# A change to a kernel

A Trainium2 kernel in Tile for eight cores. Each change is traced through the code before it is run; then its result is given, and at the end why.

## The inputs

From the reference program:

~~~python
D_MODEL = 1024
BATCH = 1
SEQ = 2048
DEPTH = 1
N_MEM = 256
GRID_W = 64
HEAD_DIM = 128
D_MIX = 2 * D_MODEL
A_WIDTH = D_MIX // 2
A_HEADS = A_WIDTH // HEAD_DIM
A_KV_HEADS = A_HEADS // 4
A_GROUP = A_HEADS // A_KV_HEADS
A_KV_WIDTH = A_KV_HEADS * HEAD_DIM
Q_BLOCK = 128
ROPE_AXIS_DIM = HEAD_DIM // 2
ROPE_THETA = 10000.0
B_WIDTH = D_MIX // 4
B_HEADS = B_WIDTH // HEAD_DIM
B_QKV_WIDTH = 3 * B_WIDTH
N_DIR = 2
CONV_K = 5
CHUNK = 64
M_WIDTH = D_MIX // 4
M_HEADS = M_WIDTH // HEAD_DIM
IN_WIDTHS = (A_WIDTH, A_KV_WIDTH, A_KV_WIDTH, B_QKV_WIDTH, N_DIR * B_HEADS, N_DIR * B_HEADS, M_WIDTH, D_MIX)
IN_WIDTH = A_WIDTH + 2 * A_KV_WIDTH + B_QKV_WIDTH + 2 * N_DIR * B_HEADS + M_WIDTH + D_MIX
EPS = 1e-6
kernel_name = "hybrid_parallel_axialgqa_gdeltanet_memxattn"
_drawn_inputs = setup_float32
def setup_float32(seed: int = 0) -> dict:
    key = jax.random.key(0)
    ks = jax.random.split(key, 16)
    f32 = jnp.float32
    nrm = lambda k, shp: jax.random.normal(k, shp, f32)
    dt = jnp.exp(jax.random.uniform(ks[8], (DEPTH, N_DIR, B_HEADS), f32, np.log(1e-3), np.log(1e-1)))
    return {
        "x": nrm(ks[0], (BATCH, SEQ, D_MODEL)),
        "mem": nrm(ks[1], (BATCH, N_MEM, D_MODEL)),
        "norm_pre_w": 1.0 + 0.02 * nrm(ks[2], (DEPTH, D_MODEL)),
        "w_in": nrm(ks[3], (DEPTH, D_MODEL, IN_WIDTH)) * D_MODEL ** -0.5,
        "q_norm_w": 1.0 + 0.02 * nrm(ks[4], (DEPTH, HEAD_DIM)),
        "k_norm_w": 1.0 + 0.02 * nrm(ks[5], (DEPTH, HEAD_DIM)),
        "conv_w": nrm(ks[6], (DEPTH, CONV_K, B_QKV_WIDTH)) * CONV_K ** -0.5,
        "a_log": jnp.log(jax.random.uniform(ks[7], (DEPTH, N_DIR, B_HEADS), f32, 1.0, 16.0)),
        "dt_bias": dt + jnp.log(-jnp.expm1(-dt)),
        "delta_norm_w": 1.0 + 0.02 * nrm(ks[9], (DEPTH, HEAD_DIM)),
        "mem_norm_w": 1.0 + 0.02 * nrm(ks[10], (DEPTH, D_MODEL)),
        "w_mem_kv": nrm(ks[11], (DEPTH, D_MODEL, 2 * M_WIDTH)) * D_MODEL ** -0.5,
        "w_out": nrm(ks[12], (DEPTH, D_MIX, D_MODEL)) * D_MIX ** -0.5,
        "norm_post_w": 1.0 + 0.02 * nrm(ks[13], (DEPTH, D_MODEL)),
    }
def setup_float32(seed=0):
    import zlib
    import numpy as np
    out = dict(_drawn_inputs(seed))
    spreads = {}
    factors = {'q_norm_w': 8.0,
     'k_norm_w': 8.0,
     'delta_norm_w': 3.708,
     'mem_norm_w': 8.0,
     'norm_post_w': 3.878}
    for name, (base, spread) in spreads.items():
        noise = np.random.default_rng([zlib.crc32(name.encode()), seed]).standard_normal(out[name].shape)
        drawn = base * np.exp(spread * noise) if base else spread * noise
        out[name] = __import__('jax').numpy.asarray(drawn.astype(out[name].dtype))
    for name, factor in factors.items():
        out[name] = (out[name] * factor).astype(out[name].dtype)
    return out
def setup_inputs():
    return {k: jnp.asarray(v).astype(jnp.bfloat16) for k, v in setup_float32(0).items()}
~~~

## The kernel

This version passes the check below.

~~~python
import math
import ml_dtypes
import numpy as np
import concourse.bass as bass
from concourse import mybir
BF = mybir.dt.bfloat16
F32 = mybir.dt.float32
U16 = mybir.dt.uint16
ACT = mybir.ActivationFunctionType
ALU = mybir.AluOpType
AX = mybir.AxisListType
PSUM = bass.MemoryType.PSUM
GROUP = [list(range(8))]
S = 2048
D = 1024
TOK = 256
NT = 16
EPS = 1e-6
ALL = ("core_a", "core_b", "hbm")
C_MNEG, C_ID, C_BD, C_M5, C_M5T, C_M6T, C_INC = (128 * i for i in range(7))
C_IST = 896
C_MST = 928
C_ROT = 1088
C_SEL = 1216
C_D = 1232
C_W = 1234
def input_shard_spec():
    return {
        "x": (None, ALL, None),
        "w_mem_kv": (None, None, ALL),
        "a_log": (None, "hbm", ("core_a", "core_b")),
        "dt_bias": (None, "hbm", ("core_a", "core_b")),
    }
def _dir_table():
    tab = np.zeros((2, 128, C_W), np.float32)
    r = np.arange(128)
    for d in range(2):
        t = tab[d]
        row, col = r[:, None], r[None, :]
        before = (row < col) if d == 0 else (row > col)
        upto = before | (row == col)
        t[:, C_MNEG : C_MNEG + 128] = np.where(upto, 0.0, -30000.0)
        t[:, C_ID : C_ID + 128] = np.eye(128)
        t[:, C_BD : C_BD + 128] = (row // 32) == (col // 32)
        after = (row > col) if d == 0 else (row < col)
        def lev(l):
            return after & ((row >> l) != (col >> l)) & ((row >> (l + 1)) == (col >> (l + 1)))
        t[:, C_M5 : C_M5 + 128] = lev(5)
        t[:, C_M5T : C_M5T + 128] = lev(5).T
        t[:, C_M6T : C_M6T + 128] = lev(6).T
        t[:, C_INC : C_INC + 128] = upto
        for p in range(128):
            t[p, C_IST + p % 32] = 1.0
        for l in range(5):
            m = lev(l)[:32, :32]
            t[:, C_MST + 32 * l : C_MST + 32 * (l + 1)] = np.tile(m, (4, 1))
        for i in range(128):
            q = (i % 64) // 32
            if q == 0:
                t[i + 32, C_ROT + i] = -1.0
            else:
                t[i - 32, C_ROT + i] = 1.0
        for p in range(64):
            t[p, C_SEL + p // 4] = 1.0
        t[:, C_D] = d
        t[:, C_D + 1] = 1 - d
    return tab.reshape(256, C_W).astype(ml_dtypes.bfloat16)
def _rope_table():
    inv = 10000.0 ** (-np.arange(0, 64, 2, dtype=np.float64) / 64)
    tok = np.arange(S)
    ang = np.zeros((128, S))
    for d in range(128):
        pos = tok // 64 if d < 64 else tok % 64
        ang[d] = pos * inv[d % 32]
    out = np.zeros((8, 128, 2, TOK), np.float32)
    for c in range(8):
        a = ang[:, c * TOK : (c + 1) * TOK]
        out[c, :, 0] = np.cos(a)
        out[c, :, 1] = np.sin(a)
    return out.reshape(1024, 2 * TOK)
def kernel(tc, ins, outs):
    nc = tc.nc
    out = outs[0]
    pe, ve, sc, gp, sy = nc.tensor, nc.vector, nc.scalar, nc.gpsimd, nc.sync
    lowp = nc.allow_low_precision(reason="bf16 operands, fp32 accumulation")
    lowp.__enter__()
    x, mem, w_in = ins["x"], ins["mem"], ins["w_in"]
    dirt = nc.inline_tensor(_dir_table(), name="dirtab")
    ropet = nc.inline_tensor(_rope_table(), name="ropetab")
    pid_s = sy.partition_id()
    dir_a = sc.partition_id() % 2
    import contextlib
    es = contextlib.ExitStack()
    P = es.enter_context(tc.tile_pool(name="main", bufs=1))
    W = es.enter_context(tc.tile_pool(name="wts", bufs=5))
    T2 = es.enter_context(tc.tile_pool(name="tmp2", bufs=2))
    T1 = es.enter_context(tc.tile_pool(name="tmp1", bufs=1))
    PS = es.enter_context(tc.tile_pool(name="ps", bufs=2, space=PSUM))
    PT1 = es.enter_context(tc.tile_pool(name="pt1", bufs=1, space=PSUM))
    PD = es.enter_context(tc.tile_pool(name="pd", bufs=2, space=PSUM))
    def behind(inst, others):
        for o in others:
            tc.add_manual_dep(
                inst.ins, o.ins.name, mybir.DependencyInfo(mybir.DependencyClass.NoSync, mybir.DependencyReason.DATA), reason="activation table order"
            )
        return inst
    early_ln, silus, late_ln, sends, mids, soft = [], [], [], [], [], []
    def acc(name="s"):
        return PS.tile([128, 1024], F32, name=name, tag="s")
    def after(inst, other):
        tc.add_manual_dep(inst.ins, other.ins.name, mybir.DependencyInfo(mybir.DependencyClass.Sync, mybir.DependencyReason.DATA), reason="load behind exchange")
    def wload(col, tick=None):
        t = W.tile([128, 8, 512], BF, name="w", tag="w")
        ld = sy.dma_start(out=t[:], in_=w_in[0].rearrange("(k p) c -> p k c", p=128)[:, :, col : col + 512])
        if tick is not None:
            after(ld, tick)
        return t
    sc.preload_act_table_set("natural_log_exp_and_others")
    xt = P.tile([128, 2, D], BF, name="xt", tag="xt4")
    for t in range(2):
        sy.dma_start(out=xt[:, t, :], in_=x[0, t * 128 : (t + 1) * 128, :])
    cb = P.tile([128, C_W], BF, name="cb")
    sy.dma_start(out=cb[:], in_=dirt[bass.ds((pid_s % 2) * 128, 128), :])
    vec = P.tile([128, 64], BF, name="vec")
    V_PRE, V_MEM, V_Q, V_K, V_DN, V_AL, V_DT, V_CW = 0, 8, 16, 17, 18, 19, 20, 24
    sc.dma_start(out=vec[:, V_PRE : V_PRE + 8], in_=ins["norm_pre_w"][0].rearrange("(k p) -> p k", p=128))
    wab = P.tile([128, 8, 16], BF, name="wab")
    sc.dma_start(out=wab[:], in_=w_in[0].rearrange("(k p) c -> p k c", p=128)[:, :, 3072:3088])
    wq_b = wload(1536)
    sy.dma_start(out=vec[:, V_MEM : V_MEM + 8], in_=ins["mem_norm_w"][0].rearrange("(k p) -> p k", p=128))
    for nm, c in (("q_norm_w", V_Q), ("k_norm_w", V_K), ("delta_norm_w", V_DN)):
        sy.dma_start(out=vec[:, c : c + 1], in_=ins[nm][0].rearrange("(p o) -> p o", o=1))
    sy.dma_start(out=vec[:, V_AL : V_AL + 1], in_=ins["a_log"][0].to_broadcast([128, 1]))
    sy.dma_start(out=vec[:, V_DT : V_DT + 1], in_=ins["dt_bias"][0].to_broadcast([128, 1]))
    wk_b = wload(2048)
    memt = P.tile([128, 2, D], BF, name="memt", tag="m4")
    sy.dma_start(out=memt[:], in_=mem[0].rearrange("(t p) d -> p t d", p=128))
    wm = P.tile([128, 8, 128], BF, name="wm", tag="w2")
    sy.dma_start(out=wm[:], in_=ins["w_mem_kv"][0].rearrange("(k p) c -> p k c", p=128))
    wv_b = wload(2560)
    cwv = ins["conv_w"][0].rearrange("t (s c) -> s c t", s=3)
    for s in range(3):
        sy.dma_start(
            out=vec[:, V_CW + 5 * s : V_CW + 5 * (s + 1)],
            in_=cwv[s, bass.ds((pid_s // 2) * 128, 128), :],
        )
    rope = P.tile([128, 2, TOK], F32, name="rope", tag="r2")
    sy.dma_start(out=rope[:], in_=ropet[bass.ds(pid_s * 128, 128), :].rearrange("p (a b) -> p a b", a=2))
    w_kv = wload(1024)
    w_z = []
    vf = P.tile([128, 64], F32, name="vf")
    ident = cb[:, C_ID : C_ID + 128]
    ones_bf = P.tile([128, 128], BF, name="ones_bf")
    ve.memset(ones_bf[:], 1.0)
    ones_f = P.tile([128, 128], F32, name="ones_f")
    gp.memset(ones_f[:], 1.0)
    dflag = P.tile([128, 2], F32, name="dflag")
    incf = P.tile([128, 128], F32, name="incf")
    epst = P.tile([128, 1], F32, name="epst")
    gp.memset(epst[:], EPS)
    qkvp = P.tile([128, 3, S + 4], BF, name="qkvp", tag="q12")
    ve.memset(qkvp[:, :, 0:2], 0.0)
    ve.memset(qkvp[:, :, S + 2 : S + 4], 0.0)
    with tc.manual_schedule(engines={mybir.EngineType.PE}):
        def norm_transpose(src, vcol, name):
            junk = T1.tile([128, D], BF, name="junk", tag="junk")
            ss = P.tile([128, 2], F32, name=name + "ss")
            for t in range(2):
                sc.activation(junk[:], src[:, t, :], ACT.Square, accum_out=ss[:, t : t + 1])
            rs = P.tile([128, 2], F32, name=name + "rs")
            sc.activation(rs[:], ss[:], ACT.Ln, scale=1.0 / D, bias=epst[:])
            early_ln.append(sc.activation(rs[:], rs[:], ACT.Exp, scale=-0.5))
            xs = P.tile([128, 2, D], BF, name=name + "xs", tag="xs4")
            for t in range(2):
                ve.tensor_scalar(out=xs[:, t, :], in0=src[:, t, :], scalar1=rs[:, t : t + 1], scalar2=None, op0=ALU.mult)
            ht = P.tile([128, 8, TOK], BF, name=name + "ht", tag="h4" if name == "x" else "mh4")
            for b in range(2):
                tr = PD.tile([128, 4, TOK], BF, name="trx", tag="d")
                for j in range(4):
                    for t in range(2):
                        k = b * 4 + j
                        pe.transpose(tr[:, j, t * 128 : (t + 1) * 128], xs[:, t, k * 128 : (k + 1) * 128], ident)
                for j in range(4):
                    k = b * 4 + j
                    if b == 0:
                        ve.tensor_scalar(out=ht[:, k, :], in0=tr[:, j, :], scalar1=vf[:, vcol + k : vcol + k + 1], scalar2=None, op0=ALU.mult)
                    else:
                        sc.activation(ht[:, k, :], tr[:, j, :], ACT.Copy, scale=vf[:, vcol + k : vcol + k + 1])
            return ht
        ve.tensor_copy(out=vf[:, 0:8], in_=vec[:, 0:8])
        hT = norm_transpose(xt, V_PRE, "x")
        def proj_T(ps, w, wc, start_col):
            for k in range(8):
                mm = pe.matmul(ps[:, start_col : start_col + TOK], lhsT=w[:, k, wc : wc + 128], rhs=hT[:, k, :], start=(k == 0), stop=(k == 7))
            return mm
        send1 = P.tile([128, 8, 768], BF, name="send1", tag="s12")
        sendab = P.tile([128, 8, 4], F32, name="sendab")
        pab = PD.tile([128, 32], F32, name="pab", tag="d")
        for t in range(2):
            for k in range(8):
                pe.matmul(pab[:, t * 16 : t * 16 + 16], lhsT=hT[:, k, t * 128 : (t + 1) * 128], rhs=wab[:, k, :], start=(k == 0), stop=(k == 7))
        for t in range(2):
            for ab in range(2):
                ve.tensor_copy(
                    out=sendab[:, :, t * 2 + ab].rearrange("p (h d) -> p h d", d=2),
                    in_=pab[:, t * 16 + ab * 8 : t * 16 + ab * 8 + 8].rearrange("p (d h) -> p h d", d=2),
                )
        abr = P.tile([128, 8, 4], F32, name="abr")
        with tc.collective(replica_groups=GROUP, shared_outs=[abr[:]], sems=1) as cc:
            (rsem,) = cc.sems
            i1 = cc.remote_dma_broadcast_einops(abr[:], sendab[:], remote_sem=rsem, rearrange="R p S f -> S p R f")
            cc.wait_inc(rsem, i1, acquire=[abr[:]])
        for s, wt in enumerate((wq_b, wk_b, wv_b)):
            ps = acc()
            for j in range(4):
                proj_T(ps, wt, j * 128, j * TOK)
            for hp in range(2):
                dst = send1[:, hp * 4 : hp * 4 + 4, s * TOK : (s + 1) * TOK].rearrange("p (h d) f -> p h d f", d=2)
                src = ps[:, hp * 512 : hp * 512 + 512].rearrange("p (h f) -> p h f", h=2).unsqueeze(2).to_broadcast([128, 2, 2, TOK])
                if hp == 0:
                    sc.copy(dst, src)
                else:
                    sends.append(ve.tensor_copy(out=dst, in_=src))
        ve.tensor_copy(out=vf[:, 16:21], in_=vec[:, 16:21])
        behind(ve.tensor_copy(out=vf[:, 24:39], in_=vec[:, 24:39]), sends)
        ve.tensor_copy(out=dflag[:], in_=cb[:, C_D : C_D + 2])
        ve.tensor_copy(out=incf[:], in_=cb[:, C_INC : C_INC + 128])
        with tc.collective(replica_groups=GROUP, shared_outs=[qkvp[:]], sems=1, stream=1) as cc:
            (rsem,) = cc.sems
            i2 = cc.remote_dma_broadcast_einops(
                qkvp[:, :, 2 : S + 2], send1[:].rearrange("p S (s f) -> p S s f", s=3), remote_sem=rsem, rearrange="R p S s f -> S p s (R f)"
            )
            cc.wait_inc(rsem, i2, acquire=[qkvp[:]])
        def rope_consts(vcol, scale, name):
            wv = vf[:, vcol : vcol + 1]
            cs = P.tile([128, TOK], BF, name=name + "c")
            ve.tensor_scalar(out=cs[:], in0=rope[:, 0, :], scalar1=wv, scalar2=scale, op0=ALU.mult, op1=ALU.mult)
            rt = P.tile([128, 128], BF, name=name + "r")
            ve.tensor_scalar(out=rt[:], in0=cb[:, C_ROT : C_ROT + 128], scalar1=wv, scalar2=None, op0=ALU.mult)
            sn = P.tile([128, TOK], BF, name=name + "s")
            ve.tensor_scalar(out=sn[:], in0=rope[:, 1, :], scalar1=scale, scalar2=None, op0=ALU.mult)
            return cs, sn, rt
        rk_c = rope_consts(V_K, 1.0, "rk")
        rq_c = rope_consts(V_Q, 128.0**-0.5, "rq")
        def rope_norm(ps, prt, pss, consts, dst):
            cs, sn, rt = consts
            raw = T2.tile([128, 512], BF, name="raw", tag="raw")
            ve.tensor_copy(out=raw[:], in_=ps)
            sq = T2.tile([128, 512], BF, name="sq", tag="sq")
            sc.activation(sq[:], ps, ACT.Square)
            pe.matmul(prt, lhsT=rt[:], rhs=raw[:], start=True, stop=True)
            pe.matmul(pss, lhsT=ones_bf[:], rhs=sq[:], start=True, stop=True)
            rb = T2.tile([128, 512], F32, name="rsb", tag="rsb")
            behind(sc.activation(rb[:], pss, ACT.Ln, scale=1.0 / 128, bias=epst[:]), late_ln)
            ex = sc.activation(rb[:], rb[:], ACT.Exp, scale=-0.5)
            t1 = T2.tile([128, 512], F32, name="rt1", tag="rt1")
            v = lambda a: a.rearrange("p (h f) -> p h f", h=2)
            ve.tensor_tensor(out=v(t1[:]), in0=v(raw[:]), in1=cs[:].unsqueeze(1).to_broadcast([128, 2, TOK]), op=ALU.mult)
            t2 = T1.tile([128, 512], F32, name="rt2", tag="junk")
            ve.tensor_tensor(out=v(t2[:]), in0=v(prt), in1=sn[:].unsqueeze(1).to_broadcast([128, 2, TOK]), op=ALU.mult)
            ve.tensor_tensor(out=t1[:], in0=t1[:], in1=t2[:], op=ALU.add)
            ve.tensor_tensor(out=dst, in0=t1[:], in1=rb[:], op=ALU.mult)
            return ex
        behind(ve.tensor_copy(out=vf[:, 8:16], in_=vec[:, 8:16]), sends[:2])
        mT = norm_transpose(memt, V_MEM, "m")
        send2 = T2.tile([128, 1280], BF, name="send2", tag="pp")
        pm = acc("pm")
        for t in range(2):
            for k in range(8):
                pe.matmul(pm[:, t * 128 : (t + 1) * 128], lhsT=mT[:, k, t * 128 : (t + 1) * 128], rhs=wm[:, k, :], start=(k == 0), stop=(k == 7))
        sc.copy(send2[:, 1024:1280], pm[:, 0:256])
        pk = acc("pk")
        for g in range(2):
            proj_T(pk, w_kv, g * 128, g * TOK)
        pv = acc("pv")
        for t in range(2):
            for k in range(8):
                pe.matmul(pv[:, t * 256 : (t + 1) * 256], lhsT=hT[:, k, t * 128 : (t + 1) * 128], rhs=w_kv[:, k, 256:512], start=(k == 0), stop=(k == 7))
        early_ln.append(rope_norm(pk[:, 0:512], pk[:, 512:1024], pv[:, 512:1024], rk_c, send2[:, 0:512]))
        sc.copy(send2[:, 512:1024], pv[:, 0:512])
        kv = P.tile([128, 8, 1280], BF, name="kv")
        with tc.collective(replica_groups=GROUP, shared_outs=[kv[:]], sems=1, stream=2) as cc:
            (rsem,) = cc.sems
            i1 = cc.remote_dma_broadcast_einops(kv[:], send2[:], remote_sem=rsem, repeat="R p f -> S p R f")
            cc.wait_inc(rsem, i1, acquire=[kv[:]])
        abf = abr[:].rearrange("p r (t a) -> p a (r t)", a=2)
        abo = P.tile([128, 2, 16], F32, name="abo")
        abt = P.tile([128, 2, 16], F32, name="abt")
        first = ve.tensor_scalar(out=abo[:], in0=abf, scalar1=dflag[:, 1:2], scalar2=None, op0=ALU.mult)
        behind(first, sends)
        first = ve.tensor_scalar(out=abt[:], in0=abf[:, :, ::-1], scalar1=dflag[:, 0:1], scalar2=None, op0=ALU.mult)
        behind(first, sends)
        ve.tensor_tensor(out=abo[:], in0=abo[:], in1=abt[:], op=ALU.add)
        spx = P.tile([128, 2, 16], F32, name="spx")
        ve.tensor_scalar(out=spx[:, 0, :], in0=abo[:, 0, :], scalar1=vf[:, V_DT : V_DT + 1], scalar2=None, op0=ALU.add)
        ve.tensor_scalar(out=spx[:, 1, :], in0=abo[:, 1, :], scalar1=-1.0, scalar2=None, op0=ALU.mult)
        spa = P.tile([128, 2, 16], F32, name="spa")
        sc.activation(spa[:], spx[:], ACT.Abs)
        sc.activation(spa[:], spa[:], ACT.Exp, scale=-1.0)
        early_ln.append(sc.activation(spa[:], spa[:], ACT.Ln, bias=1.0))
        ve.scalar_tensor_tensor(out=spa[:], in0=spx[:], scalar=0.0, in1=spa[:], op0=ALU.max, op1=ALU.add)
        eal = P.tile([128, 1], F32, name="eal")
        early_ln.append(sc.activation(eal[:], vf[:, V_AL : V_AL + 1], ACT.Exp))
        gt = P.tile([128, 16], F32, name="gt")
        ve.tensor_scalar(out=gt[:], in0=spa[:, 0, :], scalar1=eal[:], scalar2=-1.0, op0=ALU.mult, op1=ALU.mult)
        pg = PD.tile([128, 32], F32, name="pg", tag="d")
        pe.matmul(pg[:, 0:16], lhsT=incf[:], rhs=gt[:], start=True, stop=True)
        pe.matmul(pg[:, 16:32], lhsT=ones_f[:], rhs=gt[:], start=True, stop=True)
        gc = P.tile([128, 32], F32, name="gc")
        ve.tensor_copy(out=gc[:], in_=pg[:])
        dg = P.tile([128, 15, 128], BF, name="dg", tag="d4")
        gp.tensor_tensor(
            out=dg[:], in0=ident.unsqueeze(1).to_broadcast([128, 15, 128]), in1=vf[:, V_CW : V_CW + 15].unsqueeze(2).to_broadcast([128, 15, 128]), op=ALU.mult
        )
        qs = P.tile([128, 3, S], BF, name="qs", tag="s12")
        slot_off = [(dir_a * (15 - 2 * t) + t) * 128 for t in range(NT)]
        for t in range(NT):
            pc = PD.tile([128, 3, 128], F32, name="pc", tag="d")
            for s in range(3):
                for a in range(5):
                    lastc = pe.matmul(pc[:, s, :], lhsT=dg[:, s * 5 + a, :], rhs=qkvp[:, s, t * 128 + a : t * 128 + a + 128], start=(a == 0), stop=(a == 4))
            silus.append(behind(sc.activation(qs[:, :, bass.ds(slot_off[t], 128)], pc[:], ACT.Silu), early_ln))
        tick = silus[0]
        for i in range(4):
            w_z.append(wload(3600 + 512 * i, tick))
        w_q = [wload(0), wload(512)]
        w_mq = wload(3088)
        w_o = []
        for i in range(4):
            t = W.tile([128, 4, D], BF, name="w", tag="w")
            sy.dma_start(out=t[:], in_=ins["w_out"][0, i * 512 : (i + 1) * 512, :].rearrange("(k p) c -> p k c", p=128))
            w_o.append(t)
        npw = P.tile([128, D], BF, name="npw")
        sy.dma_start(out=npw[:], in_=ins["norm_post_w"][0:1, :].to_broadcast([128, D]))
    late_ln.append(behind(sc.preload_act_table_set("natural_log_exp_and_others"), silus))
    lastg = lastc
    sqd = P.tile([128, 2, S], BF, name="sqd", tag="e8")
    pss = PD.tile([128, 32], F32, name="pss2", tag="d")
    for h in range(4):
        sl = slice(h * 512, (h + 1) * 512)
        ve.tensor_tensor(out=sqd[:, :, sl], in0=qs[:, 0:2, sl], in1=qs[:, 0:2, sl], op=ALU.mult)
    for s in range(2):
        for t in range(NT):
            c = s * 16 + t
            pe.matmul(pss[:, c : c + 1], lhsT=sqd[:, s, t * 128 : (t + 1) * 128], rhs=ones_bf[:, 0:1], start=True, stop=True)
    lnr = P.tile([128, 32], F32, name="lnr")
    behind(sc.activation(lnr[:], pss[:], ACT.Ln, bias=epst[:]), late_ln)
    ve.tensor_scalar(out=lnr[:], in0=lnr[:], scalar1=-0.5, scalar2=None, op0=ALU.mult)
    lnrq, lnrk = lnr[:, 0:16], lnr[:, 16:32]
    crr = P.tile([128, 3, 16], F32, name="crr")
    ve.tensor_tensor(out=crr[:, 0, :], in0=lnrk, in1=gc[:, 0:16], op=ALU.subtract)
    ve.scalar_tensor_tensor(out=crr[:, 1, :], in0=lnrq, scalar=-0.5 * math.log(128.0), in1=gc[:, 0:16], op0=ALU.add, op1=ALU.add)
    ve.tensor_tensor(out=crr[:, 2, :], in0=lnrk, in1=gc[:, 0:16], op=ALU.add)
    ve.tensor_tensor(out=crr[:, 2, :], in0=crr[:, 2, :], in1=spa[:, 1, :], op=ALU.subtract)
    scl = P.tile([128, 5, 16], F32, name="scl")
    ve.tensor_tensor(out=scl[:, 0, :], in0=crr[:, 0, :], in1=gc[:, 16:32], op=ALU.add)
    ve.tensor_copy(out=scl[:, 1:3, :], in_=crr[:, 1:3, :])
    ve.tensor_copy(out=scl[:, 3, :], in_=gc[:, 16:32])
    ve.tensor_scalar(out=scl[:, 4, :], in0=spa[:, 1, :], scalar1=-1.0, scalar2=None, op0=ALU.mult)
    sce = P.tile([128, 5, 16], F32, name="sce")
    mids.append(sc.activation(sce[:], scl[:], ACT.Exp))
    kt_s, r2_s, kb_s, dc_s, bv_s = (sce[:, i, :] for i in range(5))
    r2b = P.tile([128, 16], BF, name="r2b")
    ve.tensor_copy(out=r2b[:], in_=r2_s)
    rows = P.tile([128, 3, 16, 4], BF, name="rows")
    gp.memset(rows[:], 1.0)
    for i, o in ((0, 0), (1, 2), (2, 2)):
        ve.tensor_copy(out=rows[:, i, :, o], in_=crr[:, i, :])
        ve.tensor_tensor(out=rows[:, i, :, o + 1], in0=crr[:, i, :], in1=rows[:, i, :, o], op=ALU.subtract)
    prw = PD.tile([64, 3, 128], BF, name="prw", tag="d")
    for i in range(3):
        pe.transpose(prw[:, i, :], rows[:, i].rearrange("p t f -> p (t f)"), ident)
    r12 = P.tile([64, 256], BF, name="r12")
    ve.tensor_copy(out=r12[:], in_=prw[:, 1:3, :].rearrange("p a b -> p (a b)"))
    ltx = P.tile([64, 16, 128], BF, name="ltx", tag="d4")
    lt0 = P.tile([64, 128], BF, name="lt0")
    ve.tensor_copy(out=lt0[:], in_=prw[:, 0, :])
    for h in range(4):
        hs = slice(h * 4, h * 4 + 4)
        ve.tensor_tensor(
            out=ltx[:, hs],
            in0=lt0[:].unsqueeze(1).to_broadcast([64, 4, 128]),
            in1=cb[0:64, C_SEL + h * 4 : C_SEL + h * 4 + 4].unsqueeze(2).to_broadcast([64, 4, 128]),
            op=ALU.mult,
        )
    mneg2 = cb[:, C_MNEG : C_MNEG + 128]
    E = P.tile([128, 16, 2, 128], BF, name="E", tag="e8")
    GE = P.tile([128, 16, 2, 128], BF, name="GE", tag="ge8")
    for tp in range(8):
        pe_t = PD.tile([128, 2, 2, 128], F32, name="pet", tag="d")
        for j in range(2):
            t = tp * 2 + j
            dst = pe_t[:, j].rearrange("p a b -> p (a b)")
            pe.matmul(dst, lhsT=ltx[:, t, :], rhs=r12[:], start=True, stop=False)
            pe.matmul(pe_t[:, j], lhsT=ident, rhs=mneg2.unsqueeze(1).to_broadcast([128, 2, 128]), start=False, stop=True)
        mids.append(sc.activation(E[:, tp * 2 : tp * 2 + 2], pe_t[:], ACT.Exp))
        pg_t = PD.tile([128, 2, 2, 128], F32, name="pgt", tag="d")
        for j in range(2):
            t = tp * 2 + j
            ts = slice(t * 128, (t + 1) * 128)
            pe.matmul(pg_t[:, j], lhsT=qs[:, 1, ts], rhs=qs[:, 0:2, ts], start=True, stop=True)
        ve.tensor_tensor(out=GE[:, tp * 2 : tp * 2 + 2], in0=pg_t[:], in1=E[:, tp * 2 : tp * 2 + 2], op=ALU.mult)
    q12 = P.tile([128, 3, 16, 128], BF, name="q12", tag="q12")
    LTbd, qhT, uu = q12[:, 0], q12[:, 1], q12[:, 2]
    for h in range(2):
        ts = slice(h * 8, h * 8 + 8)
        ve.tensor_tensor(out=LTbd[:, ts], in0=GE[:, ts, 1, :], in1=cb[:, C_BD : C_BD + 128].unsqueeze(1).to_broadcast([128, 8, 128]), op=ALU.mult)
    x3 = P.tile([128, 3, 16, 32], BF, name="x3", tag="xt4")
    Xst, XTs, Yn = x3[:, 0], x3[:, 1], x3[:, 2]
    Xbd = P.tile([128, 16, 128], BF, name="Xbd", tag="m4")
    XTb = P.tile([128, 16, 128], BF, name="XTb", tag="xs4")
    gp.tensor_copy(out=Xst, in_=cb[:, C_IST : C_IST + 32].unsqueeze(1).to_broadcast([128, 16, 32]))
    bd4 = cb[:, C_BD : C_BD + 128].rearrange("p (b c) -> p b c", b=4)
    def expand(dst, src, t0, n):
        for t in range(t0, t0 + n, n):
            ve.tensor_tensor(
                out=dst[:, t : t + n].rearrange("p t (b c) -> p t b c", b=4),
                in0=src[:, t : t + n].unsqueeze(2).to_broadcast([128, n, 4, 32]),
                in1=bd4.unsqueeze(1).to_broadcast([128, n, 4, 32]),
                op=ALU.mult,
            )
    for l in range(5):
        msk = cb[:, C_MST + 32 * l : C_MST + 32 * (l + 1)].bitcast(U16)
        for h in range(2):
            t0 = h * 8
            ts = slice(t0, t0 + 8)
            mb = msk.unsqueeze(1).to_broadcast([128, 8, 32])
            py = PD.tile([128, 8, 32], F32, name="py", tag="d")
            for t in range(t0, t0 + 8):
                pe.matmul(py[:, t - t0, :], lhsT=LTbd[:, t, :], rhs=Xst[:, t, :], start=True, stop=True)
            sc.activation(Yn[:, ts], py[:], ACT.Copy, scale=-1.0)
            if l == 0:
                ve.copy_predicated(Xst[:, ts], mb, Yn[:, ts])
            else:
                pz = PD.tile([128, 8, 32], F32, name="pz", tag="d")
                for t in range(t0, t0 + 8):
                    pe.matmul(pz[:, t - t0, :], lhsT=XTb[:, t, :], rhs=Yn[:, t, :], start=True, stop=True)
                ve.copy_predicated(Xst[:, ts], mb, pz[:])
            ve.transpose(XTs[:, ts].rearrange("p t c -> p (t c)"), Xst[:, ts].rearrange("p t c -> p (t c)"))
            expand(XTb, XTs, t0, 8)
            if l == 4:
                expand(Xbd, Xst, t0, 8)
    Y5 = P.tile([128, 16, 128], BF, name="Y5", tag="mh4")
    m5 = cb[:, C_M5 : C_M5 + 128].bitcast(U16).unsqueeze(1).to_broadcast([128, 4, 128])
    m5t = cb[:, C_M5T : C_M5T + 128].bitcast(U16).unsqueeze(1).to_broadcast([128, 4, 128])
    m6t = cb[:, C_M6T : C_M6T + 128].bitcast(U16).unsqueeze(1).to_broadcast([128, 4, 128])
    def grp():
        return PD.tile([128, 4, 128], F32, name="pgrp", tag="d")
    for lev in (5, 6):
        for q in range(4):
            ts = slice(q * 4, q * 4 + 4)
            py = grp()
            for j in range(4):
                pe.matmul(py[:, j, :], lhsT=GE[:, q * 4 + j, 1, :], rhs=Xbd[:, q * 4 + j, :], start=True, stop=True)
            sc.activation(Y5[:, ts], py[:], ACT.Copy, scale=-1.0)
            if lev == 5:
                pz = grp()
                for j in range(4):
                    pe.matmul(pz[:, j, :], lhsT=XTb[:, q * 4 + j, :], rhs=Y5[:, q * 4 + j, :], start=True, stop=True)
                ve.copy_predicated(Xbd[:, ts], m5, pz[:])
            pz = grp()
            for j in range(4):
                pe.matmul(pz[:, j, :], lhsT=Y5[:, q * 4 + j, :], rhs=XTb[:, q * 4 + j, :], start=True, stop=True)
            ve.copy_predicated(XTb[:, ts], m5t if lev == 5 else m6t, pz[:])
    kvb = P.tile([128, 2, 16, 128], BF, name="kvb", tag="e8")
    kbt, vbt = kvb[:, 0], kvb[:, 1]
    ktl = P.tile([128, 16, 128], BF, name="ktl", tag="d4")
    wT = P.tile([128, 16, 128], BF, name="wT", tag="m4")
    for q in range(4):
        ts = slice(q * 4, q * 4 + 4)
        ptr = PD.tile([128, 2, 4, 128], BF, name="ptr", tag="d")
        for j in range(4):
            t = q * 4 + j
            for s in range(2):
                pe.transpose(ptr[:, s, j, :], qs[:, 1 + s, t * 128 : (t + 1) * 128], ident)
        def bc(a):
            return a[:, ts].unsqueeze(2).to_broadcast([128, 4, 128])
        ve.tensor_tensor(out=kbt[:, ts], in0=ptr[:, 0], in1=bc(kb_s), op=ALU.mult)
        ve.tensor_tensor(out=ktl[:, ts], in0=ptr[:, 0], in1=bc(kt_s), op=ALU.mult)
        ve.tensor_tensor(out=vbt[:, ts], in0=ptr[:, 1], in1=bc(bv_s), op=ALU.mult)
        pq = grp()
        for j in range(4):
            t = q * 4 + j
            pe.matmul(pq[:, j, :], lhsT=r2b[:, t : t + 1].to_broadcast([128, 128]), rhs=ident, start=True, stop=True)
        ve.tensor_tensor(out=qhT[:, ts], in0=pq[:], in1=qs[:, 0, q * 512 : (q + 1) * 512].rearrange("p (a b) -> p a b", a=4), op=ALU.mult)
    for q in range(4):
        ts = slice(q * 4, q * 4 + 4)
        pu = grp()
        for j in range(4):
            t = q * 4 + j
            pe.matmul(pu[:, j, :], lhsT=XTb[:, t, :], rhs=vbt[:, t, :], start=True, stop=True)
        sc.copy(uu[:, ts], pu[:])
        pw = grp()
        for j in range(4):
            t = q * 4 + j
            pe.matmul(pw[:, j, :], lhsT=kbt[:, t, :], rhs=XTb[:, t, :], start=True, stop=True)
        sc.copy(wT[:, ts], pw[:])
    send3 = P.tile([128, S], BF, name="send3", tag="e8")
    st_f = [P.tile([128, 128], F32, name=f"stf{i}") for i in range(2)]
    st_b = [P.tile([128, 128], BF, name=f"stb{i}") for i in range(2)]
    gp.memset(st_f[0][:], 0.0)
    gp.memset(st_b[0][:], 0.0)
    for t in range(NT):
        sf, sb, sfn, sbn = st_f[t % 2], st_b[t % 2], st_f[(t + 1) % 2], st_b[(t + 1) % 2]
        p1 = PD.tile([128, 128], F32, name="p1", tag="d")
        pe.matmul(p1[:], lhsT=wT[:, t, :], rhs=sb[:], start=True, stop=True)
        vn = T2.tile([128, 128], BF, name="vn", tag="vn")
        ve.tensor_tensor(out=vn[:], in0=uu[:, t, :], in1=p1[:], op=ALU.subtract)
        if t < NT - 1:
            p3 = PD.tile([128, 128], F32, name="p3", tag="d")
            pe.matmul(p3[:], lhsT=ktl[:, t, :], rhs=vn[:], start=True, stop=True)
            dct = dc_s[:, t : t + 1]
            ve.scalar_tensor_tensor(out=sbn[:], in0=sf[:], scalar=dct, in1=p3[:], op0=ALU.mult, op1=ALU.add)
            ve.scalar_tensor_tensor(out=sfn[:], in0=sf[:], scalar=dct, in1=p3[:], op0=ALU.mult, op1=ALU.add)
        p2 = PD.tile([128, 128], F32, name="p2", tag="d")
        pe.matmul(p2[:], lhsT=sb[:], rhs=qhT[:, t, :], start=True, stop=False)
        pe.matmul(p2[:], lhsT=vn[:], rhs=GE[:, t, 0, :], start=False, stop=True)
        sc.copy(send3[:, bass.ds(slot_off[t], 128)], p2[:])
    rec3 = P.tile([128, 8, TOK], BF, name="rec3", tag="s12")
    with tc.collective(replica_groups=GROUP, shared_outs=[rec3[:]], sems=1) as cc:
        (rsem,) = cc.sems
        i1 = cc.remote_dma_broadcast_einops(rec3[:], send3[:].rearrange("p (S f) -> p S f", S=8), remote_sem=rsem, rearrange="R p S f -> S p R f")
        cc.wait_inc(rsem, i1, acquire=[rec3[:]])
    mixT = P.tile([128, 16, TOK], BF, name="mixT")
    gz = P.tile([128, 16, TOK], BF, name="gz")
    for b in range(4):
        ps = acc()
        for j in range(4):
            lastg = proj_T(ps, w_z[b], j * 128, j * TOK)
        gb = gz[:, 4 * b : 4 * b + 4, :].rearrange("p h f -> p (h f)")
        sc.copy(gb, ps[:])
    qT = P.tile([128, 8, TOK], BF, name="qT")
    for hb in range(2):
        ps = acc("pq0")
        for j in range(4):
            proj_T(ps, w_q[hb], j * 128, j * TOK)
        ph = acc("pq1")
        for h in range(2):
            cs = slice(h * 512, h * 512 + 512)
            mids.append(rope_norm(ps[:, cs], ps[:, cs], ph[:, cs], rq_c, qT[:, hb * 4 + h * 2 : hb * 4 + h * 2 + 2, :].rearrange("p h f -> p (h f)")))
    mqT = P.tile([128, 4, TOK], BF, name="mqT", tag="w2")
    ps = acc("pmq")
    for j in range(4):
        proj_T(ps, w_mq, j * 128, j * TOK)
    ve.tensor_scalar(out=mqT[:].rearrange("p h f -> p (h f)"), in0=ps[:], scalar1=128.0**-0.5, scalar2=None, op0=ALU.mult)
    gates = [behind(sc.activation(gz[:, 8 * b : 8 * b + 8], gz[:, 8 * b : 8 * b + 8], ACT.Silu), mids) for b in (1, 0)]
    soft.append(behind(sc.preload_act_table_set("natural_log_exp_and_others"), gates))
    mkT = P.tile([128, 4, 256], BF, name="mkT", tag="r2")
    ptr = PT1.tile([128, 4, 256], BF, name="ptm", tag="tr")
    for h in range(4):
        for mt in range(2):
            behind(pe.transpose(ptr[:, h, mt * 128 : (mt + 1) * 128], kv[:, h, 1024 + mt * 128 : 1024 + (mt + 1) * 128], ident), [lastg])
    ve.tensor_copy(out=mkT[:], in_=ptr[:])
    def finish(po, rsum, blk0, qt):
        rinv = T2.tile([128, 4], F32, name="rinv", tag="rinv")
        ve.reciprocal(out=rinv[:], in_=rsum)
        rib = T2.tile([128, 4], BF, name="rib", tag="rib")
        ve.tensor_copy(out=rib[:], in_=rinv[:])
        pr = PT1.tile([128, 4, 128], F32, name="pr", tag="tr")
        for h in range(4):
            pe.matmul(pr[:, h, :], lhsT=rib[:, h : h + 1].to_broadcast([128, 128]), rhs=ident, start=True, stop=True)
        gt_ = T1.tile([128, 4, 128], F32, name="gtt", tag="junk")
        qsl = slice(qt * 128, (qt + 1) * 128)
        ve.tensor_tensor(out=gt_[:], in0=pr[:], in1=gz[:, blk0 : blk0 + 4, qsl], op=ALU.mult)
        ve.tensor_tensor(out=mixT[:, blk0 : blk0 + 4, qsl], in0=po[:], in1=gt_[:], op=ALU.mult)
    for qt in range(2):
        qsl = slice(qt * 128, (qt + 1) * 128)
        rsum = T2.tile([128, 4], F32, name="rsm", tag="rsm")
        pmT = T1.tile([128, 2, 4, 128], BF, name="pmT", tag="pmT")
        ptr = PT1.tile([128, 2, 4, 128], BF, name="ptm2", tag="tr")
        ps = acc("pms")
        for h in range(4):
            pe.matmul(ps[:, h * 256 : (h + 1) * 256], lhsT=mqT[:, h, qsl], rhs=mkT[:, h, :], start=True, stop=True)
        nm = T2.tile([128, 4], F32, name="nmm", tag="nmm")
        ve.tensor_reduce(out=nm[:], in_=ps[:].rearrange("p (h m) -> p h m", h=4), axis=AX.X, op=ALU.max, negate=True)
        pm_ = T2.tile([128, 4, 256], BF, name="pms", tag="pp")
        for h in range(4):
            behind(
                sc.activation(pm_[:, h, :], ps[:, h * 256 : (h + 1) * 256], ACT.Exp, bias=nm[:, h : h + 1], accum_out=rsum[:, h : h + 1]), soft
            )
            for mt in range(2):
                pe.transpose(ptr[:, mt, h, :], pm_[:, h, mt * 128 : (mt + 1) * 128], ident)
        ve.tensor_copy(out=pmT[:], in_=ptr[:])
        po = PT1.tile([128, 4, 128], F32, name="po", tag="po")
        for h in range(4):
            for mt in range(2):
                pe.matmul(po[:, h, :], lhsT=kv[:, 4 + h, 1024 + mt * 128 : 1024 + (mt + 1) * 128], rhs=pmT[:, mt, h, :], start=(mt == 0), stop=(mt == 1))
        finish(po, rsum[:], 12, qt)
    x2 = P.tile([128, 2, D], BF, name="x2", tag="xt4")
    sy.dma_start(out=x2[:], in_=x[0].rearrange("(t p) d -> p t d", p=128))
    ov = out[0].rearrange("(r q p) d -> q p r d", r=8, q=2)
    pys = [None, None]
    maxes = []
    def delta_out():
        obv = P.tile([128, 2, 4, TOK], F32, name="obv", tag="q12")
        ob, orv = obv[:, 0], obv[:, 1]
        r3 = rec3[:].rearrange("p (h d) f -> p h d f", d=2)
        behind(ve.tensor_tensor(out=ob, in0=r3[:, :, 0, :], in1=r3[:, :, 1, :], op=ALU.add), maxes)
        osq = T2.tile([128, 4, TOK], BF, name="osq", tag="fin")
        sc.activation(osq[:], ob, ACT.Square)
        for b in range(2):
            ps = PD.tile([128, 512], F32, name="pob", tag="d")
            pe.matmul(ps[:], lhsT=ones_bf[:], rhs=osq[:, 2 * b : 2 * b + 2].rearrange("p h f -> p (h f)"), start=True, stop=True)
            sc.activation(orv[:, 2 * b : 2 * b + 2].rearrange("p h f -> p (h f)"), ps[:], ACT.Ln, scale=1.0 / 128, bias=epst[:])
        sc.activation(orv, orv, ACT.Exp, scale=-0.5)
        ve.scalar_tensor_tensor(out=ob, in0=ob, scalar=vf[:, V_DN : V_DN + 1], in1=orv, op0=ALU.mult, op1=ALU.mult)
        ve.tensor_tensor(out=mixT[:, 8:12, :], in0=ob, in1=gz[:, 8:12, :], op=ALU.mult)
    def scores(u):
        qt, g, h = u // 8, (u // 4) % 2, u % 4
        mx = T2.tile([128, 2], F32, name="mx", tag="mx")
        nm = T2.tile([128, 1], F32, name="nma", tag="nma")
        halves = []
        for c in range(2):
            ps = acc("sc")
            for k in range(2):
                r = 4 * c + 2 * k
                pe.matmul(
                    ps[:, k * 512 : (k + 1) * 512].rearrange("p (r f) -> p r f", r=2),
                    lhsT=qT[:, g * 4 + h, qt * 128 : (qt + 1) * 128],
                    rhs=kv[:, r : r + 2, g * 256 : (g + 1) * 256],
                    start=True,
                    stop=True,
                )
            maxes.append(ve.tensor_reduce(out=mx[:, c : c + 1], in_=ps[:], axis=AX.X, op=ALU.max))
            halves.append(ps)
        ve.tensor_reduce(out=nm[:], in_=mx[:], axis=AX.X, op=ALU.max, negate=True)
        return halves, nm
    def project(qt, blocks):
        if pys[qt] is None:
            pys[qt] = [PD.tile([128, 512], F32, name=f"py{qt}{c}", tag="d") for c in range(2)]
        for b in blocks:
            for c in range(2):
                pe.matmul(
                    pys[qt][c][:],
                    lhsT=mixT[:, b, qt * 128 : (qt + 1) * 128],
                    rhs=w_o[b // 4][:, b % 4, c * 512 : (c + 1) * 512],
                    start=(b == 12),
                    stop=(b == 7),
                )
    def emit(qt):
        ss = T2.tile([128, 2], F32, name="oss", tag="oss")
        junk = T1.tile([128, 2, 512], BF, name="ojk", tag="junk")
        for c in range(2):
            sc.activation(junk[:, c], pys[qt][c][:], ACT.Square, accum_out=ss[:, c : c + 1])
        rs = T2.tile([128, 1], F32, name="ors", tag="ors")
        ve.tensor_tensor(out=rs[:], in0=ss[:, 0:1], in1=ss[:, 1:2], op=ALU.add)
        sc.activation(rs[:], rs[:], ACT.Ln, scale=1.0 / D, bias=epst[:])
        sc.activation(rs[:], rs[:], ACT.Exp, scale=-0.5)
        yo = T2.tile([128, D], F32, name="yo", tag="pp")
        fin = T2.tile([128, D], BF, name="fin", tag="fin")
        for c in range(2):
            cs = slice(c * 512, (c + 1) * 512)
            ve.scalar_tensor_tensor(out=yo[:, cs], in0=pys[qt][c][:], scalar=rs[:], in1=npw[:, cs], op0=ALU.mult, op1=ALU.mult)
            ve.tensor_tensor(out=fin[:, cs], in0=yo[:, cs], in1=x2[:, qt, cs], op=ALU.add)
            ev = P.tile([128, 8, 512], BF, name=f"ev{qt}{c}", tag="e8" if c == 0 else "ge8")
            with tc.collective(replica_groups=GROUP, shared_outs=[ev[:]], sems=1, stream=1 + c) as cc:
                (rsem,) = cc.sems
                i1 = cc.remote_dma_broadcast_einops(ev[:], fin[:, cs], remote_sem=rsem, repeat="R p f -> S p R f")
                cc.wait_inc(rsem, i1, acquire=[ev[:]])
            sy.dma_start(out=ov[qt, :, :, cs], in_=ev[:])
    nxt = scores(0)
    for u in range(16):
        qt, g, h = u // 8, (u // 4) % 2, u % 4
        halves, nm = nxt
        if h == 0:
            rsum = T2.tile([128, 4], F32, name="rsa", tag="rsa")
            po = PT1.tile([128, 4, 128], F32, name="po", tag="po")
        if h % 2 == 0:
            pT = T2.tile([128, 16, 2, 128], BF, name="pT", tag="pT")
        r2 = T2.tile([128, 2], F32, name="r2", tag="r2")
        pp = T2.tile([128, S], BF, name="pp", tag="pp")
        for c in range(2):
            sc.activation(pp[:, c * 1024 : (c + 1) * 1024], halves[c][:], ACT.Exp, bias=nm[:], accum_out=r2[:, c : c + 1])
        if u < 15:
            nxt = scores(u + 1)
        ve.tensor_tensor(out=rsum[:, h : h + 1], in0=r2[:, 0:1], in1=r2[:, 1:2], op=ALU.add)
        for b in range(2):
            tr = PT1.tile([128, 8, 128], BF, name="tr", tag="tr")
            for j in range(8):
                kt = b * 8 + j
                pe.transpose(tr[:, j, :], pp[:, kt * 128 : (kt + 1) * 128], ident)
            if b == 0 or u < 6:
                sc.copy(pT[:, b * 8 : b * 8 + 8, h % 2, :], tr[:])
            else:
                ve.tensor_copy(out=pT[:, b * 8 : b * 8 + 8, h % 2, :], in_=tr[:])
        if h % 2 == 1:
            for kt in range(16):
                r, t = kt // 2, kt % 2
                pe.matmul(po[:, h - 1 : h + 1, :], lhsT=kv[:, r, 512 + t * 256 + g * 128 : 512 + t * 256 + (g + 1) * 128], rhs=pT[:, kt], start=(kt == 0), stop=(kt == 15))
        if h == 3:
            finish(po, rsum[:], g * 4, qt)
        if u == 8:
            delta_out()
        if u == 9:
            project(0, [12, 13, 14, 15, 8, 9, 10, 11, 0, 1, 2, 3, 4, 5, 6, 7])
            emit(0)
        if u == 13:
            project(1, [12, 13, 14, 15, 8, 9, 10, 11, 0, 1, 2, 3])
    project(1, [4, 5, 6, 7])
    emit(1)
    es.close()
    lowp.__exit__(None, None, None)
~~~

## The check

Each version is built for the chip and then run in the instruction-level simulator with its race detector on. The run must end, and the outputs must be finite and agree with the reference within bounds. A version can fail by a data race, a semaphore race, a deadlock, NaN or inf, wrong values, a read of memory that it has not written, or a refusal by the build. The simulator fills memory that was never written with NaN and refuses most reads of bytes that still belong to an earlier tile. Tile gives a tile its slot at its first write; tiles of one tag take their slots in the order in which the code first writes them, while other ready work may be reordered; a deadlock over slots is found when the kernel is built.

## Change 1, to the kernel above

~~~diff
--- before.py
+++ after.py
@@ -242,10 +242,10 @@
             return cs, sn, rt
         rk_c = rope_consts(V_K, 1.0, "rk")
         rq_c = rope_consts(V_Q, 128.0**-0.5, "rq")
-        def rope_norm(ps, prt, pss, consts, dst):
+        def rope_norm(ps, prt, pss, consts, dst, en):
             cs, sn, rt = consts
             raw = T2.tile([128, 512], BF, name="raw", tag="raw")
-            ve.tensor_copy(out=raw[:], in_=ps)
+            (ve.tensor_copy if en is ve else sc.copy)(out=raw[:], in_=ps)
             sq = T2.tile([128, 512], BF, name="sq", tag="sq")
             sc.activation(sq[:], ps, ACT.Square)
             pe.matmul(prt, lhsT=rt[:], rhs=raw[:], start=True, stop=True)
@@ -255,11 +255,11 @@
             ex = sc.activation(rb[:], rb[:], ACT.Exp, scale=-0.5)
             t1 = T2.tile([128, 512], F32, name="rt1", tag="rt1")
             v = lambda a: a.rearrange("p (h f) -> p h f", h=2)
-            ve.tensor_tensor(out=v(t1[:]), in0=v(raw[:]), in1=cs[:].unsqueeze(1).to_broadcast([128, 2, TOK]), op=ALU.mult)
+            en.tensor_tensor(out=v(t1[:]), in0=v(raw[:]), in1=cs[:].unsqueeze(1).to_broadcast([128, 2, TOK]), op=ALU.mult)
             t2 = T1.tile([128, 512], F32, name="rt2", tag="junk")
             ve.tensor_tensor(out=v(t2[:]), in0=v(prt), in1=sn[:].unsqueeze(1).to_broadcast([128, 2, TOK]), op=ALU.mult)
-            ve.tensor_tensor(out=t1[:], in0=t1[:], in1=t2[:], op=ALU.add)
-            ve.tensor_tensor(out=dst, in0=t1[:], in1=rb[:], op=ALU.mult)
+            en.tensor_tensor(out=t1[:], in0=t1[:], in1=t2[:], op=ALU.add)
+            en.tensor_tensor(out=dst, in0=t1[:], in1=rb[:], op=ALU.mult)
             return ex
         behind(ve.tensor_copy(out=vf[:, 8:16], in_=vec[:, 8:16]), sends[:2])
         mT = norm_transpose(memt, V_MEM, "m")
@@ -276,7 +276,7 @@
         for t in range(2):
             for k in range(8):
                 pe.matmul(pv[:, t * 256 : (t + 1) * 256], lhsT=hT[:, k, t * 128 : (t + 1) * 128], rhs=w_kv[:, k, 256:512], start=(k == 0), stop=(k == 7))
-        early_ln.append(rope_norm(pk[:, 0:512], pk[:, 512:1024], pv[:, 512:1024], rk_c, send2[:, 0:512]))
+        early_ln.append(rope_norm(pk[:, 0:512], pk[:, 512:1024], pv[:, 512:1024], rk_c, send2[:, 0:512], ve))
         sc.copy(send2[:, 512:1024], pv[:, 0:512])
         kv = P.tile([128, 8, 1280], BF, name="kv")
         with tc.collective(replica_groups=GROUP, shared_outs=[kv[:]], sems=1, stream=2) as cc:
@@ -321,10 +321,10 @@
                     lastc = pe.matmul(pc[:, s, :], lhsT=dg[:, s * 5 + a, :], rhs=qkvp[:, s, t * 128 + a : t * 128 + a + 128], start=(a == 0), stop=(a == 4))
             silus.append(behind(sc.activation(qs[:, :, bass.ds(slot_off[t], 128)], pc[:], ACT.Silu), early_ln))
         tick = silus[0]
+        w_q = [wload(0, tick), wload(512, tick)]
+        w_mq = wload(3088, tick)
         for i in range(4):
             w_z.append(wload(3600 + 512 * i, tick))
-        w_q = [wload(0), wload(512)]
-        w_mq = wload(3088)
         w_o = []
         for i in range(4):
             t = W.tile([128, 4, D], BF, name="w", tag="w")
@@ -334,12 +334,20 @@
         sy.dma_start(out=npw[:], in_=ins["norm_post_w"][0:1, :].to_broadcast([128, D]))
     late_ln.append(behind(sc.preload_act_table_set("natural_log_exp_and_others"), silus))
     lastg = lastc
+    qT = P.tile([128, 8, TOK], BF, name="qT")
+    for hb in range(2):
+        ps = acc("pq0")
+        for j in range(4):
+            proj_T(ps, w_q[hb], j * 128, j * TOK)
+        ph = acc("pq1")
+        for h in range(2):
+            cs = slice(h * 512, h * 512 + 512)
+            mids.append(rope_norm(ps[:, cs], ps[:, cs], ph[:, cs], rq_c, qT[:, hb * 4 + h * 2 : hb * 4 + h * 2 + 2, :].rearrange("p h f -> p (h f)"), gp))
     sqd = P.tile([128, 2, S], BF, name="sqd", tag="e8")
     pss = PD.tile([128, 32], F32, name="pss2", tag="d")
-    for h in range(4):
-        sl = slice(h * 512, (h + 1) * 512)
-        ve.tensor_tensor(out=sqd[:, :, sl], in0=qs[:, 0:2, sl], in1=qs[:, 0:2, sl], op=ALU.mult)
-    for s in range(2):
+    behind(sc.activation(sqd[:, 1], qs[:, 1], ACT.Square), late_ln)
+    ve.tensor_tensor(out=sqd[:, 0], in0=qs[:, 0], in1=qs[:, 0], op=ALU.mult)
+    for s in (0, 1):
         for t in range(NT):
             c = s * 16 + t
             pe.matmul(pss[:, c : c + 1], lhsT=sqd[:, s, t * 128 : (t + 1) * 128], rhs=ones_bf[:, 0:1], start=True, stop=True)
@@ -377,7 +385,7 @@
     ve.tensor_copy(out=lt0[:], in_=prw[:, 0, :])
     for h in range(4):
         hs = slice(h * 4, h * 4 + 4)
-        ve.tensor_tensor(
+        (ve, ve, ve, gp)[h].tensor_tensor(
             out=ltx[:, hs],
             in0=lt0[:].unsqueeze(1).to_broadcast([64, 4, 128]),
             in1=cb[0:64, C_SEL + h * 4 : C_SEL + h * 4 + 4].unsqueeze(2).to_broadcast([64, 4, 128]),
@@ -522,29 +530,20 @@
         i1 = cc.remote_dma_broadcast_einops(rec3[:], send3[:].rearrange("p (S f) -> p S f", S=8), remote_sem=rsem, rearrange="R p S f -> S p R f")
         cc.wait_inc(rsem, i1, acquire=[rec3[:]])
     mixT = P.tile([128, 16, TOK], BF, name="mixT")
+    mqT = P.tile([128, 4, TOK], BF, name="mqT", tag="w2")
+    ps = acc("pmq")
+    for j in range(4):
+        proj_T(ps, w_mq, j * 128, j * TOK)
+    sc.activation(mqT[:].rearrange("p h f -> p (h f)"), ps[:], ACT.Copy, scale=128.0**-0.5)
     gz = P.tile([128, 16, TOK], BF, name="gz")
     for b in range(4):
         ps = acc()
         for j in range(4):
-            lastg = proj_T(ps, w_z[b], j * 128, j * TOK)
+            proj_T(ps, w_z[b], j * 128, j * TOK)
         gb = gz[:, 4 * b : 4 * b + 4, :].rearrange("p h f -> p (h f)")
         sc.copy(gb, ps[:])
-    qT = P.tile([128, 8, TOK], BF, name="qT")
-    for hb in range(2):
-        ps = acc("pq0")
-        for j in range(4):
-            proj_T(ps, w_q[hb], j * 128, j * TOK)
-        ph = acc("pq1")
-        for h in range(2):
-            cs = slice(h * 512, h * 512 + 512)
-            mids.append(rope_norm(ps[:, cs], ps[:, cs], ph[:, cs], rq_c, qT[:, hb * 4 + h * 2 : hb * 4 + h * 2 + 2, :].rearrange("p h f -> p (h f)")))
-    mqT = P.tile([128, 4, TOK], BF, name="mqT", tag="w2")
-    ps = acc("pmq")
-    for j in range(4):
-        proj_T(ps, w_mq, j * 128, j * TOK)
-    ve.tensor_scalar(out=mqT[:].rearrange("p h f -> p (h f)"), in0=ps[:], scalar1=128.0**-0.5, scalar2=None, op0=ALU.mult)
     gates = [behind(sc.activation(gz[:, 8 * b : 8 * b + 8], gz[:, 8 * b : 8 * b + 8], ACT.Silu), mids) for b in (1, 0)]
-    soft.append(behind(sc.preload_act_table_set("natural_log_exp_and_others"), gates))
+    (behind(sc.preload_act_table_set("natural_log_exp_and_others"), gates))
     mkT = P.tile([128, 4, 256], BF, name="mkT", tag="r2")
     ptr = PT1.tile([128, 4, 256], BF, name="ptm", tag="tr")
     for h in range(4):
@@ -627,11 +626,12 @@
         return halves, nm
     def project(qt, blocks):
         if pys[qt] is None:
-            pys[qt] = [PD.tile([128, 512], F32, name=f"py{qt}{c}", tag="d") for c in range(2)]
+            py = acc(f"py{qt}")
+            pys[qt] = [py[:, 0:512], py[:, 512:1024]]
         for b in blocks:
             for c in range(2):
                 pe.matmul(
-                    pys[qt][c][:],
+                    pys[qt][c],
                     lhsT=mixT[:, b, qt * 128 : (qt + 1) * 128],
                     rhs=w_o[b // 4][:, b % 4, c * 512 : (c + 1) * 512],
                     start=(b == 12),
@@ -641,7 +641,7 @@
         ss = T2.tile([128, 2], F32, name="oss", tag="oss")
         junk = T1.tile([128, 2, 512], BF, name="ojk", tag="junk")
         for c in range(2):
-            sc.activation(junk[:, c], pys[qt][c][:], ACT.Square, accum_out=ss[:, c : c + 1])
+            sc.activation(junk[:, c], pys[qt][c], ACT.Square, accum_out=ss[:, c : c + 1])
         rs = T2.tile([128, 1], F32, name="ors", tag="ors")
         ve.tensor_tensor(out=rs[:], in0=ss[:, 0:1], in1=ss[:, 1:2], op=ALU.add)
         sc.activation(rs[:], rs[:], ACT.Ln, scale=1.0 / D, bias=epst[:])
@@ -650,7 +650,7 @@
         fin = T2.tile([128, D], BF, name="fin", tag="fin")
         for c in range(2):
             cs = slice(c * 512, (c + 1) * 512)
-            ve.scalar_tensor_tensor(out=yo[:, cs], in0=pys[qt][c][:], scalar=rs[:], in1=npw[:, cs], op0=ALU.mult, op1=ALU.mult)
+            ve.scalar_tensor_tensor(out=yo[:, cs], in0=pys[qt][c], scalar=rs[:], in1=npw[:, cs], op0=ALU.mult, op1=ALU.mult)
             ve.tensor_tensor(out=fin[:, cs], in0=yo[:, cs], in1=x2[:, qt, cs], op=ALU.add)
             ev = P.tile([128, 8, 512], BF, name=f"ev{qt}{c}", tag="e8" if c == 0 else "ge8")
             with tc.collective(replica_groups=GROUP, shared_outs=[ev[:]], sems=1, stream=1 + c) as cc:
@@ -671,11 +671,17 @@
         pp = T2.tile([128, S], BF, name="pp", tag="pp")
         for c in range(2):
             sc.activation(pp[:, c * 1024 : (c + 1) * 1024], halves[c][:], ACT.Exp, bias=nm[:], accum_out=r2[:, c : c + 1])
+        if u == 10:
+            project(0, [12, 13, 14, 15, 8, 9, 10, 11, 0, 1, 2, 3, 4, 5, 6, 7])
+            emit(0)
         if u < 15:
             nxt = scores(u + 1)
+        else:
+            project(1, [12, 13, 14, 15, 8, 9, 10, 11, 0, 1, 2, 3])
         ve.tensor_tensor(out=rsum[:, h : h + 1], in0=r2[:, 0:1], in1=r2[:, 1:2], op=ALU.add)
         for b in range(2):
-            tr = PT1.tile([128, 8, 128], BF, name="tr", tag="tr")
+            n_tr = 2 * u + b
+            tr = (PT1 if u < 6 or n_tr % 3 == 0 else PD).tile([128, 8, 128], BF, name="tr", tag="tr" if u < 6 or n_tr % 3 == 0 else "d")
             for j in range(8):
                 kt = b * 8 + j
                 pe.transpose(tr[:, j, :], pp[:, kt * 128 : (kt + 1) * 128], ident)
@@ -691,11 +697,6 @@
             finish(po, rsum[:], g * 4, qt)
         if u == 8:
             delta_out()
-        if u == 9:
-            project(0, [12, 13, 14, 15, 8, 9, 10, 11, 0, 1, 2, 3, 4, 5, 6, 7])
-            emit(0)
-        if u == 13:
-            project(1, [12, 13, 14, 15, 8, 9, 10, 11, 0, 1, 2, 3])
     project(1, [4, 5, 6, 7])
     emit(1)
     es.close()
~~~

### Trace

1. Hunks in diff order.
- `rope_norm` gains `en`; the `raw` copy, the first product, the sum and the last product move to `en`, or ScalarE for the copy (tags raw, rt1, junk, rsb). The K call passes `ve`.
- `w_q`, `w_mq` load before `w_z`, each behind `tick` (pool W, tag w, 5 slots).
- The q projection and rope move to just after the manual section, with `gp` (PS tag s, 2 slots of 2 banks).
- `sqd` is split: half 1 on ScalarE, half 0 on VectorE (tag e8).
- `ltx` quarter 3 moves to GpSimd.
- `mqT` moves before `gz`, written by ScalarE; `lastg` stays `lastc`; `soft` stays empty.
- `py` accumulators move from PD tag d to one PS tile.
- `project(0)`/`emit(0)` move to u=10 before `scores(11)`; `project(1, first 12)` moves to u=15.
- `tr` alternates between PT1 tag tr and PD tag d from u=6.

2. GpSimd operands in `rope_norm`. Does any `gp` instruction touch PSUM, which the Trainium skill's PSUM page forbids? `en.tensor_tensor(out=v(t1[:]), in0=v(raw[:]), in1=cs...)` has `t1`, `raw`, `cs` in SBUF. The sum uses `t1`, `t2`; the last uses `t1`, `rb`, and `dst` in `qT`, all SBUF. The one line with PSUM, `in0=v(prt)`, stays `ve.tensor_tensor`. The copy of PSUM `ps` goes to `sc.copy`, since `en is ve` is false for `gp`. All three `gp` operations are legal. The copy's keywords are `out` and `in_`, while the other calls pass them by position; the documented form names those operands so. The builder signature itself is not printed.

3. GpSimd cores. `t1` is written by one `gp` instruction and read by the next. The skill's GPSIMD page warns about partitions written by a different core; here output and input are the same partitions 0-127, so each core reads its own 16. `t2` comes from VectorE and `rb` from ScalarE, both tracked tiles. No hazard remains.

4. `ps` reused as `prt`. For hb=0, h=0, `raw` and `sq` read `ps[:, 0:512]`, then the matmul with `prt` overwrites the same bank. Can it start early? Its `rhs=raw[:]` waits for the copy, and the write to `prt` is a write after the `sq` read, tracked on that tile. `pss` is `ph[:, 0:512]`, a different tile. The h=1 call uses columns 512:1024, another bank of each. Closed by the tracking of tile accesses.

5. W slots by hand. First writes: q_b 1, k_b 2, v_b 3, kv 4, w_q0 5, w_q1 in 1, w_mq in 2, z0 in 3, z1 in 4, z2 after w_q0 is done, z3 after w_q1, o0 after w_mq, o1 after z0, o2 after z1, o3 after z2. Does any tile need a slot whose holder is read only after it? w_q0 and w_q1 are read by the moved block, w_mq by `pmq`, z0..z2 by the gate loop; none of those readers needs a w_o. `w_o` is first read in `project(0)`, after all. z2 and z3 waiting on readers outside the manual section is no new shape: formerly w_q1 waited for z0, also read outside it. `tick` is `silus[0]`, which depends on convolution and early weights only, not on these loads. No cycle.

6. PS slots around the moved projections: pv, then pq0, pq1, pq0, pq1, pmq, four gate tiles, pms twice, then scores. With two slots, the second pq0 needs the first pq0 or the first pq1 released; the last reader of the first pq0 is `t2` at h=1, and that needs only `ph` and the other slot, already held. Its `Ln` is behind `late_ln`, which is behind all `silus`, which need no later PS tile. It drains.

7. Junk tag (one slot): `t2` at each call is released by the GpSimd sum, which waits for `t1` and `t2` only. The next `t2` then fits. raw, sq, rsb, rt1 have two slots and the same chain. `qT` keeps its own tag, so no space grows.

8. `sqd`: who writes each half before the matmuls? `sc.activation(sqd[:, 1], qs[:, 1], ACT.Square)` covers [128, 2048] and the VectorE line `sqd[:, 0]` the other. The loop reads columns t=0..15 of each, all written. E takes e8 after these matmuls. `ltx` at h=3 is quarter 12:16 of 16; `lt0` and `cb` are SBUF, 64 partitions. Complete.

9. Lost ordering: the memory `Exp` had been behind `soft`; now the list is empty. Could it run with the Silu set active and give garbage? The skill's ScalarE page says a missing function would give wrong results, but a compiler pass puts a load before every activation that needs one; the preload is not the only guard. No value depends on that order: `Exp` reads `ps` and `nm`, while `finish` reads `gz`, a tracked dependency on the Silu. The gates still sit behind `mids`, which contains the four rope exponentials, `sce` and E; none of those waits on a gate, so no cycle arises. Only table switches could increase.

10. `lastg` as `lastc`: the memory key transposes may now be issued earlier on TensorE. They read `kv`, guarded by `cc.wait_inc(rsem, i1, acquire=[kv[:]])`. Could TensorE block on `kv` while a peer needs this core? Every core's `send2` precedes its convolutions in the manual order, so the peer's send does not depend on later TensorE work. It closes. `mkT` takes r2 after the rope table's consts are read.

11. `py` in PS. At u=10, halves of 10 hold both s slots; their `Exp` is written before `project(0)`, and the maxima were issued in `scores(10)`. py0 takes the freed slot. `mixT` for qt=0: blocks 12-15 from memory, 0-3 at u=3, 4-7 at u=7, 8-11 from `delta_out` at u=8. All precede. `scores(11)` takes the other slot, then py0's slot after `emit(0)` reads it; `emit(0)` needs no s tile. Accumulation: `py[:, 0:512]` and `py[:, 512:1024]` are 2 KiB each, one bank per c, so `start=(b == 12)` in one does not clear the other, per the PSUM page. `pys[qt][c]` is already a view, and every `[:]` on it was dropped.

12. At u=15, py1 takes one slot after the last `Exp`; no s tile follows. Blocks 0-3 come from u=11, blocks 4-7 after `finish` at u=15, and `stop` falls at b=7. The order 12..3 then 4..7 still covers 16 blocks. Before the change py1 opened at u=13; keeping it open then would have needed a third s slot beside the two scores, but it now opens only when no scores remain.

13. The pp tag: `yo` is [128,1024] F32, 4096 bytes, same as `pp`. Order: pp9, pp10, yo0, pp11. yo0 needs pp9 released by the u=9 transposes, already written and independent of emit. pp11 needs pp10, read by u=10 transposes needing only `tr` slots. At the end pp14, pp15, yo1: likewise. `fin` order osq, fin0, fin1 unchanged. ojk shares junk with gtt, each drained locally.

14. `tr`: u=6 gives n 12 (PT1), 13 (PD); u=7 gives 14 (PD), 15 (PT1); u=10 gives 20 and 21, PD then PT1; u=15 gives 30 and 31, PT1 then PD. [128, 8, 128] BF is 2048 bytes, one bank; pool and tag use the same condition. PD now holds only `tr` and the two `pob` tiles in that stretch, each freed by its own reader. PSUM totals stay 4+2+2 banks.

15. Weighing: no step leaves a fault. The riskiest new access is py0 taking a score slot between `Exp` of unit 10 and `scores(11)`; it closes because all of `mixT` for qt=0 is complete by u=8 and `emit(0)` frees the slot without needing another s tile. Residual doubt lies in the unprinted `sc.copy` keyword form and in scheduler interplay. The forecast is a pass.

Verdict before the run: it passes the check (chance of passing: 85 in 100).

### Result

The version passed the check.

## Why change 1 passed

A near version deadlocked:

~~~text
concourse.bass_interp.DeadlockException: Deadlock detected!
Tile py0_2513 (needed by I-2514, InstMatmult from kernel.py::633) is waiting for a slot of tag 's' of pool 'ps' (bufs=2); all of that tag's slots are held by sc_2467, sc_2471.
If the tiles on a line above must be live at the same time, raise bufs= for their tag or give some of them another tag.
Core 0, ins I-2515, InstMatmult from kernel.py::633 deadlocked waiting for instruction I-2514, InstMatmult from kernel.py::633 to start in instruction I-2515
Core 0, ins I-2516, InstMatmult from kernel.py::633 deadlocked waiting for instruction I-2514, InstMatmult from kernel.py::633 to start in instruction I-2516
[cut]
~~~

From that version to this one:

~~~diff
--- before.py
+++ after.py
@@ -672,4 +672,7 @@
         for c in range(2):
             sc.activation(pp[:, c * 1024 : (c + 1) * 1024], halves[c][:], ACT.Exp, bias=nm[:], accum_out=r2[:, c : c + 1])
+        if u == 10:
+            project(0, [12, 13, 14, 15, 8, 9, 10, 11, 0, 1, 2, 3, 4, 5, 6, 7])
+            emit(0)
         if u < 15:
             nxt = scores(u + 1)
@@ -695,7 +698,4 @@
         if u == 8:
             delta_out()
-        if u == 9:
-            project(0, [12, 13, 14, 15, 8, 9, 10, 11, 0, 1, 2, 3, 4, 5, 6, 7])
-            emit(0)
     project(1, [4, 5, 6, 7])
     emit(1)
~~~

The break point is `py = acc(f"py{qt}")`: the projection accumulator now shares tag `s` (2 slots) with the score tiles. The added `if u == 10:` block stands after the two Exps of unit 10 and before `nxt = scores(u + 1)`. Both slots then hold unit 10's halves, and their last readers, the maxima and the Exps, are already written above. py0 takes one freed slot, `emit(0)` reads it out, and `scores(11)` follows.

In the near version the block stood at the end of u=9, after `nxt = scores(u + 1)` had filled both slots with unit 10's halves. The message fits this: py0_2513 waits for tag `s`, held by sc_2467 and sc_2471. Those are freed by the Exps of u=10, which write `pp`. By the order rule of the check and the printed code, the cycle closes through tag `pp`: `emit(0)` writes `yo` there before pp10, so pp10 waits for yo0, yo0 for py0, and py0 for the Exp into pp10. The cut message does not name that link. Here the order is pp9, pp10, yo0, pp11, so the Exp into pp10 waits for no projection.

The deciding rule is the one printed with the check, that tiles of one tag are first written in code order. In the first kernel `py` lay in PD tag `d`, clear of the score slots.

The trace in hindsight. The forecast was right. Step 11 decided it: "their `Exp` is written before `project(0)`", so py0 gets a slot. Step 13 supplied the other half, the order "pp9, pp10, yo0, pp11". It did not spell out that the u=9 place would put yo0 before pp10, though step 12 saw the same pressure on `s` for py1.

Two give an inexact reason. In step 5, `silus[0]` does not depend on "convolution and early weights only": it also stands behind every entry of `early_ln`, though none of those needs the late loads. In step 6, the last reader of the first pq0, `t2` at h=1, does not need `ph` at all: it reads `prt`, which lies in pq0 itself. The result settles the doubts left in step 15: the keyword form of `sc.copy` was accepted, and the scheduler found no slot cycle. Step 2 rested on an unprinted builder signature for that form. The pass says nothing of the chip, which was not run.

To carry over. When an accumulator moves into a tag shared with prefetched tiles, check that the holders' last readers are written before its first write, and that none of those readers writes a tile queued, by tag order, behind one that needs the accumulator.
